# Streaming step of a two-layer mixed recurrent-attention model with gated feed-forward blocks

A Trainium2 kernel in Tile, and a series of changes to it. Each change is traced through the code, then its result is given.

The kernel keeps the activations of 576 tokens in `x`, eight slices of 128 features, and streams weights through the four slots of `raws`. In `split_part`, ACT and DVE split a weight into a float32r high and low part, and PE adds three products per `triplet` into a PSUM bank. `ffn` schedules its window products through a `Plan`, then leaves the last down-projection units to `sweep`, whose hooks run other work at given triplet counts. A `Norm` adds each bank to `x`, subtracts a per-token estimate `cs` taken from slices 0 and 1, and gathers `a1` and `a2` for the mean and variance. Engine order follows the code under `tc.manual_schedule()`, and semaphores are derived from the accesses to each tile.

## The inputs

The reference program's inputs, by name, type and shape:

~~~text
x_prompt: float32 [1, 512, 1024]
x_sample: float32 [1, 64, 1024]
cache_k: float32 [1, 1, 256, 8, 64]
cache_v: float32 [1, 1, 256, 8, 64]
cache_logf: float32 [1, 1, 256, 8]
state_rglru_conv: float32 [1, 1, 3, 512]
state_rglru_h: float32 [1, 1, 512]
state_ffn_conv: float32 [2, 1, 2, 5632]
w_in_e: float32 [1, 1024, 2568]
b_f: float32 [1, 8]
rg_conv_w: float32 [1, 4, 512]
rg_conv_b: float32 [1, 512]
rg_wa: float32 [1, 8, 64, 64]
rg_ba: float32 [1, 512]
rg_wx: float32 [1, 8, 64, 64]
rg_bx: float32 [1, 512]
rg_lam: float32 [1, 512]
w_out_e: float32 [1, 1024, 1024]
w_in_o: float32 [1, 1024, 2048]
sgu_g: float32 [1, 1024]
sgu_b: float32 [1, 1024]
sgu_w: float32 [1, 8, 128, 128]
sgu_bias: float32 [1, 8, 128]
w_out_o: float32 [1, 1024, 1024]
ln_mix_g: float32 [2, 1024]
ln_mix_b: float32 [2, 1024]
ln_ffn_g: float32 [2, 1024]
ln_ffn_b: float32 [2, 1024]
ffn_w_up: float32 [2, 1024, 5632]
ffn_conv_w: float32 [2, 3, 5632]
ffn_conv_b: float32 [2, 5632]
ffn_w_down: float32 [2, 2816, 1024]
~~~

## The kernel

This version passes the check below. Parts that the changes do not touch are left out, as marked.

~~~python
from contextlib import ExitStack
import concourse.bass as bass
import concourse.tile as tile
from concourse import mybir
from concourse._compat import with_exitstack
import concourse._compat as _compat
def _warn_once_fixed(msg, *args, **kwargs):
    kwargs.pop("level", None)
    pass
_compat.warn_once_per_call_stack = _warn_once_fixed
_compat.log.warn_once_per_call_stack = _warn_once_fixed
try:
    import concourse.bass as _b
    _b.log.warn_once_per_call_stack = _warn_once_fixed
except Exception:
    pass
FT = mybir.dt.float32
FR = mybir.dt.float32r
I32 = mybir.dt.int32
AF = mybir.ActivationFunctionType
OP = mybir.AluOpType
D = 1024
TP = 512
TS = 64
T = TP + TS
H2 = T // 2
HALF = ((0, H2), (H2, T))
HALF4 = ((256, T), (0, 256))
DFF = 2816
NJ = DFF // 128
PAST = 256
LEAD = 3
ALPHA = 4 ** 0.25
EPS = 1e-5
NEG = -1e30
CHUNKS = ((0, 2), (2, 5), (5, 8), (8, 11), (11, 14), (14, 17), (17, 22))
RING = 5
EC = 2568
DRAW, ACCUM = 0.75, 2.9
DOWNS = {2: [], 3: [6, 7], 4: [2, 4, 7], 5: [2, 4, 6], 6: [1, 3, 6], 7: [1, 3, 5], 21: []}
# ... lines 41 to 43 left out
def dram(ap, off, dims):
    return bass.AP(tensor=ap.tensor, offset=ap.offset + off, ap=[list(d) for d in dims])
class Unit:
    def __init__(self, src, slot, nk, width=128):
        self.src, self.slot, self.nk, self.width = src, slot, nk, width
        self.raw = self.hi = self.lo = None
        self.parts = ((0, nk),)
        self.slots = list(range(nk))
class Pair:
    def __init__(self, one, two, j):
        self.one, self.two, self.j = one, two, j
        self.w = None
class Plan:
    PORT, HOP, LAND = 0.62, 0.03, 2.1
    def __init__(self):
        self.ops, self.wrote, self.read = [], {}, {}
    def add(self, eng, took, fn, reads=(), writes=(), port=False, after=(), tag=""):
        i = len(self.ops)
        deps = set(after)
# ... lines 63 to 140 left out
    def emit(self):
        for i in self.order():
            if self.ops[i][2] is not None:
                self.ops[i][2]()
@with_exitstack
def stream_step(ctx, tc, I, O):
    nc = tc.nc
    PE, ACT, DVE, POOL = nc.tensor, nc.scalar, nc.vector, nc.gpsimd
    consts = ctx.enter_context(tc.tile_pool(name="consts", bufs=1))
    raws = ctx.enter_context(tc.tile_pool(name="raws", bufs=4))
    wpool = {"A": ctx.enter_context(tc.tile_pool(name="wA", bufs=4)), "B": None}
    big = ctx.enter_context(tc.tile_pool(name="big", bufs=1))
    drams = ctx.enter_context(tc.tile_pool(name="drams", bufs=1, space=bass.MemoryType.DRAM))
    ctx.enter_context(tc.manual_schedule())
    def opened(name, bufs=1, side=None, space=None):
        es = ExitStack()
        kw = {} if space is None else {"space": space}
        p = es.enter_context(tc.tile_pool(name=name, bufs=bufs, side=side, reuse_waits="tile", **kw))
        return es, p
    x = big.tile([128, 8, T], FT, name="x")
    xh = big.tile([128, 8, T], FR, name="xh")
    xl = big.tile([128, 8, T], FR, name="xl")
    units = []
    steps = []
    def add_plain(u):
        units.append(u)
        steps.append(u)
        return u
    def wsrc(w, off, ncols, c0, k0, nk, slot):
        return Unit(dram(w, off + k0 * 128 * ncols + c0, [[ncols, 128], [128 * ncols, nk], [1, 128]]), slot, nk)
    def wunit(*a):
        return add_plain(wsrc(*a))
    def wpair(one, two, j):
        units.extend((one, two))
        return Pair(one, two, j)
    def vunit(w, ncols, c0, k0, slot, width=512):
        u = Unit(dram(w, k0 * 128 * ncols + c0, [[ncols, 128], [128 * ncols, 2], [1, width]]), slot, 2, width)
        return add_plain(u)
    def weight_list():
        w = I["w_in_e"]
        E = {}
# ... lines 182 to 192 left out
            def src(j, s, slot):
                return (w, layer * D * 2 * DFF, 2 * DFF, s * DFF + 128 * j, 0, 8, slot)
# ... lines 195 to 222 left out
    def dma_next():
        while st["dma"] < min(len(units), st["freed"] + 4):
            u = units[st["dma"]]
            st["dma"] += 1
            u.raw = raws.tile([128, 1040], FT, name="raw")
# ... lines 228 to 231 left out
            if st["step"] == 0:
                break
    def free_raw(n):
        st["freed"] += n
        dma_next()
    def wtiles(slot):
        p = wpool[slot]
        cols = 1040 if slot == "A" else 1024
        return p.tile([128, cols], FR, name="whi" + slot), p.tile([128, cols], FR, name="wlo" + slot)
# ... lines 241 to 250 left out
    def split(u):
        u.hi, u.lo = wtiles(u.slot)
        for i in range(len(u.parts) if u.parts[1:] == () else 1):
            split_part(u, i)
        free_raw(1)
    def split_part(u, i):
        c = slice(u.parts[i][0] * u.width, u.parts[i][1] * u.width)
        ACT.activation(u.hi[:, c], u.raw[:, c], AF.Copy)
        DVE.tensor_sub(u.lo[:, c], u.raw[:, c], u.hi[:, c])
    def pump(n=1):
        for _ in range(n):
            if not step_next():
                break
    def need(us):
        while any(u.hi is None for u in us):
            assert step_next()
    def retire(us):
        for u in us:
            live[u.slot] -= 1
    e0s, e0 = opened("ev0", side="left")
    mones = e0.tile([128, 128], FT, name="mones")
    DVE.memset(mones, 1.0 / D)
    mone = consts.tile([128, 8], FT, name="mone")
    DVE.memset(mone, 1.0 / D)
    jp = e0.tile([128, 384], I32, name="jp")
    POOL.iota(jp, pattern=[[1, 384]], base=0, channel_multiplier=-1)
    ident = consts.tile([128, 128], FT, name="ident")
# ... lines 278 to 281 left out
    def load_x(t):
        n = 128 if t < 4 else TS
        tl = lpool.tile([128, D], FT, name=f"xt{t}")
# ... lines 285 to 296 left out
    dma_next()
    dma_next()
    ones = e0.tile([128, 512], FT, name="ones")
    DVE.memset(ones, 1.0)
    mone4 = consts.tile([128, 8], FR, name="mone4")
    DVE.tensor_scalar(mone4, mone, 4.0, None, op0=OP.mult)
    nmone4 = consts.tile([128, 8], FR, name="nmone4")
    DVE.tensor_scalar(nmone4, mone, -4.0, None, op0=OP.mult)
    nhalf = consts.tile([128, 8], FT, name="nhalf")
    DVE.memset(nhalf, -0.5)
    cmask = ev.tile([128, 128], FT, name="cmask")
    DVE.tensor_scalar(cmask, jp[:, :128], 0.0, NEG, op0=OP.is_gt, op1=OP.mult)
    P0 = (("rg_conv_w", 16), ("rg_conv_b", 4), ("rg_ba", 4), ("rg_bx", 4), ("rg_lam", 4), ("state_rglru_h", 4),
          ("state_rglru_conv", 12), ("ln_mix_g", 16), ("ln_mix_b", 16), ("ln_ffn_g", 16), ("ln_ffn_b", 16))
    vec = consts.tile([128, 112], FT, name="vec")
    VO = {}
    bf = e0.tile([128, 8], FT, name="bf")
    POOL.dma_start(bf, dram(I["b_f"], 0, [[0, 128], [1, 8]]))
    rows0 = e0.tile([112, 128], FT, name="rows0")
# ... lines 316 to 320 left out
    def col(name, i):
        return vec[:, VO[name] + i:VO[name] + i + 1]
    tri = e0.tile([128, 384], FT, name="tri")
    DVE.tensor_scalar(tri, jp, 128.0, None, op0=OP.is_lt)
    vecF = [consts.tile([128, 264], FT, name=f"vecF{l}") for l in range(2)]
    rowsF = {}
    def load_rowsF(l):
        w, b, s = I["ffn_conv_w"], I["ffn_conv_b"], I["state_ffn_conv"]
        t = [e0.tile([88, 128], FT, name=f"rowsF{l}{i}") for i in range(3)]
# ... lines 330 to 335 left out
    def open_main():
        es, p = opened("psmain", side=None, space=bass.MemoryType.PSUM)
        ps["es"], ps["p"], ps["mm"] = es, p, ("mm", 6)
    def mmbank():
        name, n = ps["mm"]
        return ps["p"].tile([128, 512], FT, name=name, bufs=n)
    def auxbank():
        return ps["p"].tile([128, 512], FT, name="aux", bufs=2)
    cut = {"h": HALF}
    def triplet(bank, u, k, h, l, half, first, last):
        a, b = cut["h"][half]
        w = u.width
        wh, wl, k = u.hi[:, k * w:(k + 1) * w], u.lo[:, k * w:(k + 1) * w], u.slots[k]
        o = bank[:w, :b - a]
        PE.matmul(o, wh, h[:, k, a:b], start=first, stop=False)
        PE.matmul(o, wh, l[:, k, a:b], start=False, stop=False)
        PE.matmul(o, wl, h[:, k, a:b], start=False, stop=last)
    def sweep(us, half, h, l, post, outer=False, hooks=None, ks=None, extra=None):
        hooks = dict(hooks or {})
        cnt = 0
        ks = ks or list(range(us[0].nk))
        banks = [None] * len(us)
        order = [(i, k) for k in ks for i in range(len(us))] if outer else [(i, k) for i in range(len(us)) for k in ks]
        for i, k in order:
            for c in [c for c in hooks if c <= cnt]:
                hooks.pop(c)()
            if banks[i] is None:
                banks[i] = mmbank()
            triplet(banks[i], us[i], k, h, l, half, k == ks[0], k == ks[-1] and extra is None)
            cnt += 1
            if k == ks[-1]:
                if extra is not None:
                    extra(half, banks[i])
                post(i, half, banks[i])
        for c in sorted(hooks):
            hooks[c]()
    def seq(us, h, l, post, ks=None, hooks=None):
        for i, u in enumerate(us):
            need([u])
            for half in range(2):
                sweep([u], half, h, l, lambda _, hf, b, i=i: post(i, hf, b), ks=ks, hooks=hooks)
                hooks = None
            retire([u])
            pump(2)
    def kouter(us, h, l, post, ks=None, npost=None):
        banks = {}
        npost = len(us) if npost is None else npost
        ks = ks or list(range(us[0].nk))
        for k in ks:
            for i, u in enumerate(us):
                for half in range(2):
                    if (i, half) not in banks:
                        banks[i, half] = mmbank()
                    triplet(banks[i, half], u, k, h, l, half, k == ks[0], k == ks[-1])
                    if k == ks[-1] and i < npost:
                        post(i, half, banks[i, half])
        return banks
    lnp = {}
    class Norm:
        def __init__(self, g, b, first, halves=HALF, nb=96, short=False):
            self.g, self.b, self.first, self.halves, self.nb = g, b, first, halves, nb
            self.s1r, self.cs, self.a1, self.a2, self.st, self.pend = {}, {}, {}, {}, {}, {}
            self.W = max(b - a for a, b in halves)
            self.dve = 7 if halves is HALF else 4
            self.short = short
        def tmp(self, name, half, dt=FT):
            a, b = self.halves[half]
            return lnp["p"].tile([128, self.W], dt, name=f"{name}{half}")[:, :b - a]
        def post(self, m, half, bk):
            a, b = self.halves[half]
            xm, p = x[:, m, a:b], bk[:, :b - a]
            if m < 2 and self.first:
                DVE.scalar_tensor_tensor(xm, xm, ALPHA, p, op0=OP.mult, op1=OP.add)
            else:
                DVE.tensor_add(xm, xm, p)
            if m == 1:
                self.s1r[half] = self.tmp("s1r", half, FR)
                DVE.tensor_add(self.s1r[half], x[:, 0, a:b], xm)
            if m >= 2:
                self.acc(m, half)
        def shift(self):
            for half in range(2):
                a, b = self.halves[half]
                bk = auxbank()
                PE.matmul(bk[:, :b - a], mone4[:, 0:1].to_broadcast([128, 128]), self.s1r[half], start=True, stop=True)
                self.cs[half] = self.tmp("cs", half)
                ACT.activation(self.cs[half], bk[:, :b - a], AF.Copy)
            for m in (0, 1) if self.short else (2, 3, 0, 1, 4, 5, 6, 7):
                for half in range(2):
                    a, b = self.halves[half]
                    xm = x[:, m, a:b]
                    if m >= 2 and self.first:
                        DVE.scalar_tensor_tensor(xm, xm, ALPHA, self.cs[half], op0=OP.mult, op1=OP.subtract)
                    else:
                        (DVE if m < 6 or self.short else POOL).tensor_sub(xm, xm, self.cs[half])
                    if m < 2:
                        self.acc(m, half)
        def unshift(self, half, bk):
            a, b = self.halves[half]
            PE.matmul(bk[:, :b - a], nmone4[:, 0:1].to_broadcast([128, 128]), self.s1r[half], start=False, stop=True)
        def drain(self, half):
            if half in self.pend:
                m, sq = self.pend.pop(half)
                (DVE if m > 2 or self.short else POOL).tensor_add(self.a2[half], self.a2[half], sq)
        def acc(self, m, half):
            a, b = self.halves[half]
            xm = x[:, m, a:b]
            self.drain(half)
            if m == 0:
                self.a2[half] = self.tmp("a2", half)
                ACT.activation(self.a2[half], xm, AF.Square)
                return
            sq = lnp["p"].tile([128, self.W], FT, name="sq", bufs=3)[:, :b - a]
            ACT.activation(sq, xm, AF.Square)
            if m == 1:
                self.a1[half] = self.tmp("a1" if self.short else "s1r", half)
                POOL.tensor_add(self.a1[half], x[:, 0, a:b], xm)
            else:
                (DVE if m >= self.dve else POOL).tensor_add(self.a1[half], self.a1[half], xm)
            self.pend[half] = (m, sq)
            if m == 7 or (m == 6 and self.halves is not HALF and half):
                self.drain(half)
        def blocks(self, half):
            a, b = self.halves[half]
            return [(j, t, min(self.nb, b - a - t)) for j, t in enumerate(range(0, b - a, self.nb))]
        def stats(self, half):
            v = auxbank()
            bl = self.blocks(half)
            sb = lnp["p"].tile([128, 18], FT, name="sb", bufs=2)
            for q, acc in enumerate((self.a1[half], self.a2[half])):
                for j, t, n in bl:
                    PE.matmul(v[:n, 3 * q + j:3 * q + j + 1], acc[:, t:t + n], mone[:, 0:1], start=True, stop=True)
            n, w = bl[0][2], len(bl)
            if bl[-1][2] < n:
                DVE.memset(sb, 1.0)
            for j0, j1, nn in ((0, w - 1, n), (w - 1, w, bl[-1][2])) if bl[-1][2] < n else ((0, w, n),):
                DVE.tensor_copy(sb[:nn, 0:6].rearrange("p (q j) -> p q j", q=2)[:, :, j0:j1],
                                v[:nn, 0:6].rearrange("p (q j) -> p q j", q=2)[:, :, j0:j1])
            c = lambda q: sb[:n, 3 * q:3 * q + w]
            DVE.tensor_mul(c(2), c(0), c(0))
            DVE.scalar_tensor_tensor(c(2), c(1), EPS, c(2), op0=OP.add, op1=OP.subtract)
            POOL.tensor_tensor(c(3), c(2), nhalf[:n, :w], op=OP.pow)
            self.st[half] = sb
        def spread(self, half, c):
            a, b = self.halves[half]
            bk = auxbank()
            for j, t, n in self.blocks(half):
                PE.transpose(bk[:, t:t + n], self.st[half][:n, c + j:c + j + 1].to_broadcast([n, 128]), ident[:n, :n])
            return bk[:, :b - a]
        def center(self, half):
            a, b = self.halves[half]
            mu = self.spread(half, 0)
            ms = self.cs[half]
            ACT.activation(ms, mu, AF.Copy)
            for k in range(8):
                if k < 5:
                    DVE.tensor_sub(x[:, k, a:b], x[:, k, a:b], mu)
                else:
                    POOL.tensor_sub(x[:, k, a:b], x[:, k, a:b], ms)
        def scale(self, half, k0, k1):
            a, b = self.halves[half]
            if k0 == 0:
                self.rb = self.spread(half, 9)
# ... lines 499 to 509 left out
        def low(self, k, half):
            a, b = self.halves[half]
            DVE.tensor_sub(xl[:, k, a:b], x[:, k, a:b], xh[:, k, a:b])
        def hooks(self, half, at=(8, 10, 12, 16)):
            return {at[0]: lambda: self.stats(half), at[1]: lambda: self.center(half),
                    at[2]: lambda: self.scale(half, 0, 4), at[3]: lambda: self.scale(half, 4, 8)}
    def tail_units(us, norm):
        seq(us[0:1], hh, hl, lambda i, hf, b: norm.post(2, hf, b), hooks={4: norm.shift})
        seq(us[-5:-4], hh, hl, lambda i, hf, b: norm.post(3, hf, b))
# ... lines 519 to 523 left out
        retire(us)
    def first_group(us, post, norm):
        need(us)
        sweep(us, 0, xh, xl, post, outer=True, hooks=norm.hooks(1, (13, 15, 17, 20)))
        pump(2)
        for i in (0, 2):
            sweep(us[i:i + 2], 1, xh, xl, lambda q, hf, b: post(q + i, hf, b), outer=True)
            retire(us[i:i + 2])
            pump(2)
    def open_ln():
        lnp["es"], lnp["p"] = opened("lnp", side="left")
    def close_ln():
        lnp["es"].close()
# ... lines 537 to 552 left out
    NX = 579
    xc = rg.tile([128, 4, NX], FT, name="xc")
    rr = rg.tile([128, 4, NX], FT, name="rr")
    ii = rg.tile([128, 4, NX], FT, name="ii")
    DVE.memset(xbp[:, :, 0:3], 0.0)
    wax = e0.tile([128, 2, 4, 128], FT, name="wax")
# ... lines 559 to 563 left out
    lfc = e0.tile([128, 2, 8], FT, name="lfc")
# ... lines 565 to 585 left out
    def second():
        x_in(2)
        need(first[1:])
        split_part(first[1], 1)
# ... lines 590 to 599 left out
    def log_sigmoid(z, w, name):
        e, t = e0.tile([128, w], FT, name=name + "e"), e0.tile([128, w], FT, name=name + "t")
        r = ev.tile([128, w], FT, name=name)
# ... lines 603 to 615 left out
    lam = e0.tile([128, 4], FT, name="lam")
    DVE.tensor_copy(lam, vec[:, VO["rg_lam"]:VO["rg_lam"] + 4])
    c8 = ev.tile([128, 4], FT, name="c8")
# ... lines 619 to 626 left out
    cv = ev.tile([128, 2, 512], FT, name="cv")
    ckT = ev.tile([128, 4, PAST], FT, name="ckT")
    ck = e0.tile([128, 2, 512], FT, name="ck")
# ... lines 630 to 632 left out
    gg = ggp.tile([128, 4, T], FT, name="gg")
    def gb_post(j, half, bk):
        a, b = HALF[half]
        ACT.activation(gg[:, j, a:b], bk[:, :H2], AF.Gelu_apprx_tanh)
# ... lines 637 to 644 left out
    NXH = ((0, 290), (290, NX))
# ... lines 646 to 651 left out
    stg = ev.tile([128, 32], FT, name="stg")
# ... lines 653 to 685 left out
    vt = ev.tile([128, 5, 512], FT, name="vt")
# ... lines 687 to 703 left out
    lsz = e0.tile([128, 40], FT, name="lsz")
# ... lines 705 to 724 left out
    def f_post(t, n, o):
        DVE.tensor_copy(vt[:n, t, 260:], o[:, :252])
        DVE.tensor_add(lsz[:n, 8 * t:8 * t + 8], o[:, 252:], bf[:n])
# ... lines 728 to 741 left out
    nb = e0.tile([8, 832], FT, name="nb")
# ... lines 743 to 751 left out
    nbd = drams.tile([8, 832], FT, name="nbd")
    nc.sync.dma_start(nbd, nb)
    biasb = {}
    def load_bias(p):
        biasb[p] = ev.tile([128, 2, 832], FT, name="biasb", bufs=2)
        nc.sync.dma_start(biasb[p], bass.AP(tensor=nbd.tensor, offset=nbd.offset + 2 * p * 832,
                                            ap=[[0, 128], [832, 2], [1, 832]]))
# ... lines 759 to 762 left out
    def q_tiles(p):
        qh[p] = at.tile([128, TP - 128], FR, name="qh", bufs=3)
        ql[p] = at.tile([128, TP - 128], FR, name="ql", bufs=3)
    def q_first(p, half, bk):
        a, b = HALF[half]
        ACT.activation(qT[:, p, a:b], bk[:, :H2], AF.Copy, scale=0.125)
    def k_first(p, half, bk):
        a, b = HALF[half]
        DVE.tensor_copy(kT[:, p, a:b], bk[:, :H2])
# ... lines 772 to 786 left out
    def gate_h(j):
        POOL.tensor_mul(gg[:, j, :TP], gg[:, j, :TP], rr[:, j, :TP])
        POOL.tensor_mul(gg[:, j, TP:], gg[:, j, TP:], rr[:, j, 515:NX])
    def h_split(k, src):
        ACT.activation(hh[:, k, :], src, AF.Copy)
        DVE.tensor_sub(hl[:, k, :], src, hh[:, k, :])
# ... lines 793 to 797 left out
    stgT = ev.tile([32, 128], FT, name="stgT")
# ... lines 799 to 807 left out
    hh = hp.tile([128, 8, T], FR, name="hh")
    hl = hp.tile([128, 8, T], FR, name="hl")
# ... lines 810 to 838 left out
    def fillers():
# ... lines 840 to 842 left out
        for m in range(2):
            u = E["out"][m]
            need([u])
            obk[m] = [mmbank() if m == 0 else ap_.tile([128, 512], FT, name="s", bufs=2) for _ in range(2)]
# ... lines 847 to 858 left out
    PST, PTT, PVT = {}, {}, {}
# ... lines 860 to 865 left out
    def att_s(p, i):
# ... lines 867 to 870 left out
        pt = at.tile([128, 2, 512], FT, name="pt", bufs=2)
        mx = at.tile([128, 8], FT, name="mx", bufs=3)
        for e in range(2):
            r0 = 64 * e
            bk = ap_.tile([128, 512], FT, name="s", bufs=2)
# ... lines 876 to 897 left out
    def att_t(p, i):
        pt = PST.pop((p, i))
        tt = at.tile([128, 4, 256], FT, name="ptt", bufs=2)
        if i == "s":
            bk = ap_.tile([128, 512], FT, name="t", bufs=2)
# ... lines 903 to 909 left out
        else:
            for c0 in range(0, i + 1, 2):
                n = min(2, i + 1 - c0)
                bk = ap_.tile([128, 512], FT, name="t", bufs=2)
# ... lines 914 to 922 left out
    def att_v(p, i):
        tt = PTT.pop((p, i))
        if i == "s":
            o = ap_.tile([128, 512], FT, name="os", bufs=1)
# ... lines 927 to 936 left out
        if i == 3:
            PVT[p] = ap_.tile([128, 512], FT, name="o", bufs=1)
# ... lines 939 to 947 left out
    def k_out(p):
        kst = at.tile([128, 5, 128], FT, name="kst", bufs=1)
        bk = ap_.tile([128, 512], FT, name="t", bufs=2)
# ... lines 951 to 953 left out
        bk = ap_.tile([128, 512], FT, name="os", bufs=1)
# ... lines 955 to 959 left out
    NI = len(items)
    FILL = {3: (3, 4, 4, 2), 2: (7, 7, 8, 4), 1: (6, 6, 7, 4), 0: (4, 4, 2, 1), "s": (2, 2, 1, 0)}
# ... lines 962 to 991 left out
    def open_B():
        wes["es"], wpool["B"] = opened("wB", bufs=4, side="right")
# ... lines 994 to 1004 left out
    BL = {"B11": (0, 0), "B21": (4, 0), "B22": (4, H2), "t3": (0, H2)}
    def ffn(layer, prev, norm):
        up, down, tmp = Fs[layer]
        V = vecF[layer]
        fes, fp = opened("ffn", side="right")
        hb = [fp.tile([128, 580], FT, name=f"hb{i}") for i in range(4)]
        for t in hb:
            POOL.memset(t[:, 0:2], 0.0)
        stage = fp.tile([128, 4, 44], FT, name="stage")
        sv = V[:, 176:264].rearrange("p (s u) -> p u s", s=2)
        tb, S = {}, {}
        def ytile():
            return fp.tile([128, 578], FT, name="y", bufs=4)
        plan = Plan()
        ys = [ytile() for _ in range(4)]
        draw = fp.tile([128, 384], FT, name="draw")
        rawt, bank = {}, {}
        n_bank, n_aux = [0], [0]
        def halves(t, f):
            return lambda: f(t[:, 2 + H2:514], slice(0, 224)), lambda: f(t[:, 516:580], slice(224, 288))
        def newbank(key, aux=False):
            n = n_aux if aux else n_bank
            n[0] += 1
            return ("aux", n[0] % 2) if aux else ("mm", n[0] % 6)
        def mm(key, res, first, stop, lhs, rhs, reads, w=H2, aux=False, took=0.133, tag=""):
            def f():
                if first:
                    bank[key] = auxbank() if aux else mmbank()
                PE.matmul(bank[key][:, :w], lhs(), rhs(), start=first, stop=stop)
            return plan.add("PE", took, f, reads, [res], tag=tag)
# ... lines 1035 to 1038 left out
        def rres(u):
            i = pos[id(u)] % 4
            return ("raw", i, 0), ("raw", i, 1)
        def load(i):
            u = order_u[i]
            def f():
                u.raw = raws.tile([128, 1040], FT, name="raw")
                nc.sync.dma_start(u.raw[:, :u.nk * u.width].rearrange("p (k c) -> p k c", k=u.nk), u.src)
# ... lines 1047 to 1054 left out
        def sl(j, q):
            return ("S", j % 2, q, "h", 0), ("S", j % 2, q, "h", 1), ("S", j % 2, q, "l", 0), ("S", j % 2, q, "l", 1)
        def pair_weights(g, begun=False):
            j = g.j
            r1, r2 = rres(g.one), rres(g.two)
            R = lambda e, c: (g.one if e == 1 else g.two).raw[:, c]
            W = lambda q: S[j % 2][q]
# ... lines 1062 to 1078 left out
        def split_sums(g, q, r):
            j = g.j
            W = lambda: tuple(t[:, :1024] for t in S[j % 2][q])
            R = lambda: (g.two if q == 2 else g.one).raw[:, :1024]
# ... lines 1083 to 1086 left out
        def split_plain(u, par, q):
            r, w = rres(u), sl(par, q)
            n = u.nk * u.width
            def hi():
                u.hi, u.lo = S[par][q]
                ACT.activation(u.hi[:, :n], u.raw[:, :n], AF.Copy)
            plan.add("ACT", 0.1 + n * 0.00094, hi, r, w[:2], tag="dlhi")
            plan.add("DVE", 0.1 + n * 0.0011, lambda: DVE.tensor_sub(u.lo[:, :n], u.raw[:, :n], u.hi[:, :n]), r + w[:2], w[2:],
                     True, tag="dllo")
            freed(1)
        def hr(j, s):
            i = 2 * (j % 2) + s
            return ("hb", i, 0), ("hb", i, 1), ("hb", i, "state")
        def yr(j, s):
            i = 2 * (j % 2) + s
            return ("y", i, 0), ("y", i, 1)
        def hslot(j):
            return ("hidden", j % RING, "h"), ("hidden", j % RING, "l")
# ... lines 1105 to 1114 left out
        def tail_of(j):
            gy, uy = (ys[2 * (j % 2) + s] for s in range(2))
            base(j, 0)
            for s in (1, 0):
                ct = s * NJ + j
                y, t = ys[2 * (j % 2) + s], hb[2 * (j % 2) + s]
                for q in (1, 0):
                    plan.add("DVE", 0.82, lambda q=q, y=y, t=t, ct=ct: DVE.scalar_tensor_tensor(
                        y, t[:, q:q + 578], V[:, 44 * q + ct:44 * q + ct + 1], y, op0=OP.mult, op1=OP.add),
                        hr(j, s) + yr(j, s), yr(j, s), True, tag=f"conv{s}_{j}")
            plan.add("ACT", 0.69, lambda: ACT.activation(gy, gy, AF.Gelu_apprx_tanh), yr(j, 0), yr(j, 0), tag=f"gelu{j}")
            plan.add("DVE", 0.69, lambda: DVE.tensor_mul(uy[:, :TP], uy[:, :TP], gy[:, :TP]), yr(j, 0) + yr(j, 1), yr(j, 1),
                     True, tag=f"mul{j}")
            plan.add("DVE", 0.22, lambda: DVE.tensor_mul(uy[:, TP:T], uy[:, 514:578], gy[:, 514:578]), yr(j, 0) + yr(j, 1),
                     yr(j, 1), True, tag=f"mul{j}")
            hs, k = hslot(j), j % RING
            plan.add("ACT", 0.69, lambda: ACT.activation(hh[:, k, :], uy[:, :T], AF.Copy), yr(j, 1), hs[:1], tag=f"hh{j}")
            plan.add("DVE", 0.76, lambda: DVE.tensor_sub(hl[:, k, :], uy[:, :T], hh[:, k, :]), yr(j, 1) + hs[:1], hs[1:], True,
                     tag=f"hl{j}")
            for s in range(2):
                t = hb[2 * (j % 2) + s]
                plan.add("POOL", 0.4, lambda s=s, t=t: POOL.tensor_copy(
                    stage[:, :, s * NJ + j].rearrange("p (a b) -> p a b", a=2),
                    t[:, 448:580].rearrange("p (a b) -> p a b", a=2)[:, :, 64:66]), hr(j, s), (("stage", s, j),), True, tag="stage")
        def sum_tiles(tp):
            t1b, t2 = tp.tile([128, 2, 2, H2], FR, name="t1b"), tp.tile([128, 2, 4, H2], FR, name="t2")
# ... lines 1141 to 1145 left out
        def xr(k, half):
            return ("x", k, half)
        def x_sums():
            lo, hi = ([x[:, k + 2 * e:k + 2 * e + 2] for e in range(2)] for k in (0, 4))
            L = [[tuple(xr(k + 2 * e + q, h) for q in range(2)) for e in range(2)] for k in (0, 4) for h in range(2)]
# ... lines 1151 to 1192 left out
        def d_next():
# ... lines 1194 to 1199 left out
            h, l = sl(i, 1)[1], sl(i, 1)[3]
            def hi():
                u.hi, u.lo = (t[:, 512:512 + n] for t in S[i % 2][1])
                ACT.activation(u.hi, draw[:, :n], AF.Copy)
# ... lines 1204 to 1232 left out
        def window(g, nxt, prev_j, downs):
            j = g.j
            ty, tu = ys[2 * (j % 2)], ys[2 * (j % 2) + 1]
            hg, hu = hb[2 * (j % 2)], hb[2 * (j % 2) + 1]
            u2, u3, p1 = ty[:, :H2], ty[:, H2:2 * H2], tu[:, :H2]
            (r2, r3), (rp, ru) = yr(j, 0), yr(j, 1)
            state(j)
            rest = [lambda: tail_of(prev_j)]
            def before_down():
                c = dq[dn["run"]][0]
                if rest and CHUNKS[c][1] > prev_j:
                    rest.pop()()
            B = lambda n: bank[n, j][:, :H2]
            add = lambda took, fn, rd, wr, tag: plan.add("DVE", took, fn, rd, wr, tag=f"{tag}_{j}")
            res = {}
            for n, (name, q, part, op) in enumerate((("P1", 0, 0, "B11"), ("P2", 0, 1, "B21"), ("P4", 1, 0, "t4"), ("P5", 2, 1, "t1"),
                                                     ("P7", 2, 0, "t3"), ("P6", 3, 0, "t2"), ("P3", 3, 1, "B22"))):
                for _ in range(downs.count(n)):
                    before_down()
                    d_unit()
                res[name] = prod((name, j), j, q, part, op)
                if name == "P1":
                    plan.add("ACT", 0.39, lambda: ACT.activation(p1, B("P1"), AF.Copy), (res["P1"],), (rp,), tag=f"p1_{j}")
                if name == "P2":
                    add(0.45, lambda: DVE.tensor_add(hg[:, 2:2 + H2], B("P2"), p1), (res["P2"], rp), hr(j, 0)[:1], "C11")
                if name == "P6":
                    add(0.45, lambda: DVE.tensor_add(u2, B("P6"), p1), (res["P6"], rp), (r2,), "U2")
                    add(0.45, lambda: DVE.tensor_add(u3, B("P7"), u2), (res["P7"], r2), (r3,), "U3")
                    f, s = halves(hu, lambda o, c: DVE.tensor_add(o, u3[:, c], B("P5")[:, c]))
                    add(0.39, f, (res["P5"], r3), hr(j, 1)[1:2], "C12")
                    add(0.21, s, (res["P5"], r3), hr(j, 1)[1:2], "C12")
                    add(0.45, lambda: DVE.tensor_sub(hu[:, 2:2 + H2], u3, B("P4")), (res["P4"], r3), hr(j, 1)[:1], "C21")
                    add(0.45, lambda: DVE.tensor_add(u2, u2, B("P5")), (res["P5"], r2), (r2,), "U4")
                if name == "P3":
                    f, s = halves(hg, lambda o, c: DVE.tensor_add(o, u2[:, c], B("P3")[:, c]))
                    add(0.39, f, (res["P3"], r2), hr(j, 0)[1:2], "C22")
                    add(0.21, s, (res["P3"], r2), hr(j, 0)[1:2], "C22")
            for _ in range(downs.count(7)):
                before_down()
                d_unit()
            while rest:
                rest.pop()()
            base(j, 1)
            if nxt:
                pair_weights(nxt)
        def plain_second(i):
            br = [newbank(("G", 2 * i + q)) for q in range(2)]
            for k in range(8):
                for q in range(2):
# ... lines 1282 to 1285 left out
                    for e, (a, b) in enumerate(((0, 0), (0, 1), (1, 0))):
                        mm(key, r, k == 0 and e == 0, k == 7 and e == 2, lambda u=u, a=a, c=c: (u.hi, u.lo)[a][:, c],
                           lambda b=b, k=k: (xh, xl)[b][:, k, H2:], (w[2 * a + k // 4], ("B12", b, k // 2) if k < 4 else ("B", b)),
                           tag=f"G{2 * i + q}")
            for q in range(2):
                f, s = halves(hb[2 * i + q], lambda o, c, q=q: ACT.activation(o, bank["G", 2 * i + q][:, c], AF.Copy))
                r = br[q]
                plan.add("ACT", 0.33, f, (r,), hr(i, q)[1:2], tag=f"hb{i}")
# ... lines 1294 to 1299 left out
        def g_first(i, half, bk):
            ACT.activation(hb[i][:, 2:2 + H2], bk[:, :H2], AF.Copy)
        need(us)
        S[1] = [(u.hi, u.lo) for u in us]
        S[0] = [wtiles("A") for _ in range(4)]
        live["A"] += 4
        g2 = up[2]
        hooks = prev.hooks(1, (13, 15, 17, 20))
        def begin():
            (h1, l1), (h2, l2) = S[0][0], S[0][1]
# ... lines 1310 to 1312 left out
            DVE.tensor_sub(l1[:, :1024], g2.one.raw[:, :1024], h1[:, :1024])
        hooks[2] = begin
        sweep(us, 0, xh, xl, g_first, outer=True, hooks=hooks)
        retire(us)
        close_ln()
# ... lines 1318 to 1326 left out
        last = len(CHUNKS) - 1
        dl = [down[last, m] for m in range(8)]
        plain_second(1)
        base(1, 1)
        x_sum3()
        for j in range(2, NJ):
            window(up[j], up.get(j + 1), j - 1, DOWNS[j])
        assert dn["run"] == len(dq)
        for m in range(8):
            split_plain(dl[m], m // 4, m % 4)
        tail_of(NJ - 1)
        cut["h"] = norm.halves
        kb = {(m, half): newbank(("K", m, half)) for m in range(3) for half in range(2)}
        for k in range(dl[0].nk):
            for m in range(3):
                for half, (a, b) in enumerate(norm.halves):
                    s = dl[0].slots[k]
                    w = sl(0, m)
                    for n, (e, q) in enumerate(((0, 0), (0, 1), (1, 0))):
                        mm(("K", m, half), kb[m, half], k == 0 and n == 0, k == dl[0].nk - 1 and n == 2 and m < 2,
                           lambda m=m, e=e, k=k: (dl[m].hi, dl[m].lo)[e][:, 128 * k:128 * k + 128],
                           lambda q=q, s=s, a=a, b=b: (hh, hl)[q][:, s, a:b], (w[2 * e + k // 4], ("hidden", s, "hl"[q])), w=b - a,
                           took=0.0065 + (b - a) * 0.000439, tag=f"K{m}.{half}")
        plan.emit()
        st["dma"], st["freed"] = loaded["dma"], loaded["freed"]
        tes.close()
        banks = {k: bank["K", k[0], k[1]] for k in kb}
        bk = auxbank()
        sT = ytile()[:88, :256].rearrange("p (q c) -> p q c", q=2)
        for q in range(2):
            PE.transpose(bk[:88, 128 * q:128 * q + 128],
                         stage[:, 2 * q:2 * q + 2, :].rearrange("p a u -> p (a u)"), ident)
        ACT.activation(sT, bk[:88, :256].rearrange("p (q c) -> p q c", q=2), AF.Copy)
        for q in range(2):
            nc.sync.dma_start(dram(O[12 + q], layer * 4 * DFF, [[128, 88], [1, 128]]), sT[:, q])
        fes.close()
        open_ln()
        for i in range(2):
            for half in range(2):
                norm.post(i, half, banks[i, half])
        live["A"] -= 3
        def shift():
            norm.shift()
            for half in range(2):
                norm.unshift(half, banks[2, half])
                norm.post(2, half, banks[2, half])
        return dl[3:8], {2: shift}
    def ffn_tail(rest, norm):
        us, hooks = rest
        hooks.update({c: pump for c in (5, 9, 13)})
        post = lambda i, hf, b: norm.post(3 + i, hf, b)
        sweep(us, 0, hh, hl, post, hooks=hooks, extra=norm.unshift)
        hooks = norm.hooks(0, (7, 9, 11, 15))
        sweep(us[0:1], 1, hh, hl, post, extra=norm.unshift)
        live["A"] -= 1
        pump(1)
        sweep(us[1:], 1, hh, hl, lambda i, hf, b: post(i + 1, hf, b), hooks={c - 5: f for c, f in hooks.items()},
              extra=norm.unshift)
    n2 = Norm(("ln_ffn_g", 0), ("ln_ffn_b", 0), False, short=True)
    ffn_tail(ffn(0, n1, n2), n2)
    wes["es"].close()
    wpool["B"] = None
    oes, op = opened("odd", side="right")
    def u_post(m, half, bk):
        a, b = HALF[half]
        ACT.activation(x[:, m, a:b], bk[:, :H2], AF.Gelu_apprx_tanh)
    first_group([Od["u"][m] for m in range(4)], u_post, n2)
    vo = op.tile([128, 5, D], FT, name="vo")
    gB = op.tile([128, D], FT, name="gB")
    bB = op.tile([128, D], FT, name="bB")
    sB = op.tile([128, 8, 128], FT, name="sB")
    wsr = op.tile([128, 8, 128], FT, name="wsr")
    wsT = op.tile([128, 8, 128], FT, name="wsT")
# ... lines 1400 to 1403 left out
    up_mask = op.tile([128, 128], FT, name="up_mask")
    jo = op.tile([128, 128], I32, name="jo")
    POOL.iota(jo, pattern=[[1, 128]], base=0, channel_multiplier=-1)
    DVE.tensor_scalar(up_mask, jo, 0.0, None, op0=OP.is_ge)
    def vo_post(sw):
        def f(t, n, bk):
            ACT.activation(vo[:n, t, 512 * sw:512 * sw + 512], bk[:n], AF.Gelu_apprx_tanh)
        return f
    v_sweep(Od["v"][0], vo_post(0))
    for g0 in (0, 4):
# ... lines 1414 to 1416 left out
        DVE.tensor_mul(wsT[:, g0:g0 + 4], bk.rearrange("p (g t) -> p g t", g=4),
                       up_mask[:, None, :].to_broadcast([128, 4, 128]))
    bst = op.tile([128, 5, 2, 6], FT, name="bst")
    mv = op.tile([128, 5, 2], FT, name="mv")
    DVE.memset(mv, 1.0)
    rsv = op.tile([128, 5], FT, name="rsv")
# ... lines 1423 to 1439 left out
    ms = op.tile([128, 8, TS], FT, name="ms")
# ... lines 1441 to 1445 left out
    def mix(g):
# ... lines 1447 to 1449 left out
        mt = op.tile([128, T], FT, name="mt", bufs=3)
# ... lines 1451 to 1458 left out
    def mix_low(g):
        if g in mts:
            DVE.tensor_sub(hl[:, g, :], mts.pop(g), hh[:, g, :])
# ... lines 1462 to 1499 left out
    gB2 = fp.tile([128, D], FT, name="gB2")
    bB2 = fp.tile([128, D], FT, name="bB2")
    nc.sync.dma_start(gB2, dram(I["ln_ffn_g"], D, [[0, 128], [1, D]]))
    nc.sync.dma_start(bB2, dram(I["ln_ffn_b"], D, [[0, 128], [1, D]]))
    FB = ((256, 128), (384, 128), (512, 64), (0, 128), (128, 128))
    yts = {}
    def fin_t(blk, q, bk, k0=0, k1=4):
        t0, n = FB[blk]
        for k in range(k0, k1):
            PE.transpose(bk[:n, 128 * k:128 * k + 128], x[:, 4 * q + k, t0:t0 + n], ident)
        return bk[:n]
    def fin_early(blk):
        yts[blk] = (fp.tile([128, D], FT, name="yt", bufs=3) if blk < 3 else raws.tile([128, 1040], FT, name="raw")[:, :D])
        bk = fin_t(blk, 0, auxbank())
        ACT.activation(yts[blk][:FB[blk][1], 0:512], bk, AF.Copy)
    def fin_out(blk, q):
        c = slice(512 * q, 512 * q + 512)
        t0, n = FB[blk]
        y = yts[blk]
        out = dram(O[1], 512 * q, [[D, n], [1, 512]]) if blk == 2 else dram(O[0], t0 * D + 512 * q, [[D, n], [1, 512]])
        nc.sync.dma_start(out, y[:n, c])
    def fin_parts(blk):
        half, j = (0, blk) if blk < 3 else (1, blk - 3)
        n = FB[blk][1]
        sb = n4.st[half]
        return yts[blk][:n, :512], yts[blk][:n, 512:], sb[:n, j:j + 1], sb[:n, 9 + j:10 + j], sb[:n, 12 + j:13 + j], n
    def fin_shift(half):
        sb = n4.st[half]
        w = len(n4.blocks(half))
        DVE.tensor_scalar(sb[:, 15:15 + w], sb[:, 0:w], -1.0, None, op0=OP.mult)
        POOL.tensor_mul(sb[:, 12:12 + w], sb[:, 15:15 + w], sb[:, 9:9 + w])
    def fin_q0(blk, late):
        y0, _, mu, rs, nm, n = fin_parts(blk)
        if not late:
            DVE.scalar_tensor_tensor(y0, y0, mu, gB2[:n, :512], op0=OP.subtract, op1=OP.mult)
        else:
            DVE.scalar_tensor_tensor(y0, y0, rs, bB2[:n, :512], op0=OP.mult, op1=OP.add)
            fin_out(blk, 0)
    def fin_norm(blk, bk):
        _, y1, mu, rs, nm, n = fin_parts(blk)
        ACT.activation(y1, bk, AF.Identity, scale=rs, bias=nm)
    def fin_q1(blk, e0, e1):
        _, y1, mu, rs, nm, n = fin_parts(blk)
        e0.tensor_mul(y1, y1, gB2[:n, 512:])
        e1.tensor_add(y1, y1, bB2[:n, 512:])
        fin_out(blk, 1)
    def fin_a(blk):
        fin_q0(blk, False)
        fin_norm(blk, fin_t(blk, 1, auxbank()))
        fin_q0(blk, True)
        fin_q1(blk, POOL, POOL)
    def stats_a():
        n4.stats(0)
        fin_shift(0)
    post = lambda i, hf, b: n4.post(3 + i, hf, b)
    hooks = {12 + 5 * q: (lambda q=q: fin_early(q)) for q in range(3)}
    hooks.update(last_hooks)
    sweep(dl, 0, hh, hl, post, hooks=hooks, extra=n4.unshift)
    sweep(dl, 1, hh, hl, post, extra=n4.unshift,
          hooks={4: stats_a, 6: lambda: fin_early(3), 8: lambda: fin_a(0), 11: lambda: fin_early(4),
                 13: lambda: fin_a(1), 18: lambda: fin_a(2)})
    qb = {}
    for blk in (3, 4):
        qb[blk] = fin_t(blk, 1, mmbank(), 0, 3)
    for blk in (3, 4):
        fin_t(blk, 1, qb[blk], 3, 4)
    n4.stats(1)
    fin_shift(1)
    for blk in (3, 4):
        fin_q0(blk, False)
    for blk in (3, 4):
        _, y1, mu, rs, nm, n = fin_parts(blk)
        DVE.scalar_tensor_tensor(y1, qb[blk][:n], mu, gB2[:n, 512:], op0=OP.subtract, op1=OP.mult)
    for blk in (3, 4):
        fin_q0(blk, True)
    for blk in (3, 4):
        _, y1, mu, rs, nm, n = fin_parts(blk)
        DVE.scalar_tensor_tensor(y1, y1, rs, bB2[:n, 512:], op0=OP.mult, op1=OP.add)
        fin_out(blk, 1)
    fes.close()
    wes["es"].close()
    close_ln()
    hes.close()
    ps["es"].close()
_INS = ['x_prompt', 'x_sample', 'cache_k', 'cache_v', 'cache_logf', 'state_rglru_conv', 'state_rglru_h',
# ... lines 1585 to 1587 left out
_OUTS = [(1, 512, 1024), (1, 64, 1024), (1, 1, 512, 8, 64), (1, 1, 512, 8, 64), (1, 1, 512, 8),
         (1, 1, 64, 8, 64), (1, 1, 64, 8, 64), (1, 1, 64, 8), (1, 1, 3, 512), (1, 1, 512), (1, 1, 3, 512),
         (1, 1, 512), (2, 1, 2, 5632), (2, 1, 2, 5632), (1, 1, 64, 1024)]
def kernel(**inputs):
# ... lines 1592 to 1595 left out
    from concourse.bass_utils import run_bass_kernel_spmd as _run
    nc = _bacc.Bacc("TRN2", target_bir_lowering=False, num_devices=1)
    arrays, I, O = {}, {}, []
    for name in _INS:
        a = _np.ascontiguousarray(inputs[name])
        arrays[f"in_{name}_dram"] = a
        I[name] = nc.dram_tensor(f"in_{name}_dram", a.shape, _mybir.dt.from_np(a.dtype), kind="ExternalInput").ap()
    for i, shape in enumerate(_OUTS):
        O.append(nc.dram_tensor(f"out_{i}_dram", shape, _mybir.dt.float32, kind="ExternalOutput").ap())
# ... lines 1605 to 1609 left out
~~~

## The check

Each version is built for the chip and then run in the instruction-level simulator with its race detector on. The run must end, and the outputs must be finite and agree with the reference within bounds. A version can fail by a data race (a PSUM bank conflict among them), a semaphore race, a deadlock, NaN or inf, wrong values, a read of memory that it has not written, or a refusal by the build. The simulator fills memory that was never written with NaN and refuses most reads of bytes that still belong to an earlier tile. Tile gives a tile its slot at its first write; tiles of one tag take their slots in the order in which the code first writes them, while other ready work may be reordered; a deadlock over slots is found when the kernel is built.

## Change 1, to the kernel above

~~~diff
--- before.py
+++ after.py
@@ -448,7 +448,7 @@
             sq = lnp["p"].tile([128, self.W], FT, name="sq", bufs=3)[:, :b - a]
             ACT.activation(sq, xm, AF.Square)
             if m == 1:
-                self.a1[half] = self.tmp("a1" if self.short else "s1r", half)
+                self.a1[half] = self.tmp("s1r", half)
                 POOL.tensor_add(self.a1[half], x[:, 0, a:b], xm)
             else:
                 (DVE if m >= self.dve else POOL).tensor_add(self.a1[half], self.a1[half], xm)
@@ -1350,7 +1350,12 @@
         plan.emit()
         st["dma"], st["freed"] = loaded["dma"], loaded["freed"]
         tes.close()
+        open_ln()
         banks = {k: bank["K", k[0], k[1]] for k in kb}
+        for i in range(2):
+            for half in range(2):
+                norm.post(i, half, banks[i, half])
+        live["A"] -= 3
         bk = auxbank()
         sT = ytile()[:88, :256].rearrange("p (q c) -> p q c", q=2)
         for q in range(2):
@@ -1360,11 +1365,6 @@
         for q in range(2):
             nc.sync.dma_start(dram(O[12 + q], layer * 4 * DFF, [[128, 88], [1, 128]]), sT[:, q])
         fes.close()
-        open_ln()
-        for i in range(2):
-            for half in range(2):
-                norm.post(i, half, banks[i, half])
-        live["A"] -= 3
         def shift():
             norm.shift()
             for half in range(2):
@@ -1552,10 +1552,10 @@
         n4.stats(0)
         fin_shift(0)
     post = lambda i, hf, b: n4.post(3 + i, hf, b)
-    hooks = {12 + 5 * q: (lambda q=q: fin_early(q)) for q in range(3)}
+    hooks = {5 + 4 * q: (lambda q=q: fin_early(q)) for q in range(3)}
     hooks.update(last_hooks)
-    sweep(dl, 0, hh, hl, post, hooks=hooks, extra=n4.unshift)
-    sweep(dl, 1, hh, hl, post, extra=n4.unshift,
+    sweep(dl, 0, hh, hl, post, hooks=hooks)
+    sweep(dl, 1, hh, hl, post,
           hooks={4: stats_a, 6: lambda: fin_early(3), 8: lambda: fin_a(0), 11: lambda: fin_early(4),
                  13: lambda: fin_a(1), 18: lambda: fin_a(2)})
     qb = {}
@@ -1565,17 +1565,14 @@
         fin_t(blk, 1, qb[blk], 3, 4)
     n4.stats(1)
     fin_shift(1)
+    fin_q0(3, False)
+    fin_q0(4, False)
     for blk in (3, 4):
-        fin_q0(blk, False)
-    for blk in (3, 4):
-        _, y1, mu, rs, nm, n = fin_parts(blk)
-        DVE.scalar_tensor_tensor(y1, qb[blk][:n], mu, gB2[:n, 512:], op0=OP.subtract, op1=OP.mult)
-    for blk in (3, 4):
-        fin_q0(blk, True)
-    for blk in (3, 4):
-        _, y1, mu, rs, nm, n = fin_parts(blk)
-        DVE.scalar_tensor_tensor(y1, y1, rs, bB2[:n, 512:], op0=OP.mult, op1=OP.add)
-        fin_out(blk, 1)
+        fin_norm(blk, qb[blk][:FB[blk][1]])
+    fin_q0(3, True)
+    fin_q0(4, True)
+    fin_q1(4, DVE, DVE)
+    fin_q1(3, POOL, POOL)
     fes.close()
     wes["es"].close()
     close_ln()
~~~

It always places `a1` under the `s1r` name, moves `open_ln()` and the first `norm.post` calls ahead of the state output, drops `n4.unshift` from the final sweeps with earlier `fin_early` hooks, and rewrites the closing normalisation. Two things are to be checked: whether every read of `self.s1r[half]` precedes the first write of `a1[half]`, and whether `x[:, 3:8]` still receives the shift under `n4`.

`ffn`'s `shift` hook runs `norm.shift()` for `n2`: PE reads `self.s1r[half]`, and `acc` on POOL then writes `a1[half]`, now a second tile of tag `s1r0` or `s1r1`, with one slot each. Six reads of each old tile follow: `norm.unshift` for slice 2, and `extra=norm.unshift` in `ffn_tail` for slices 3 to 7.

POOL passes `a1[0]` once the half-0 sweep has made its reads, then stands at `a1[1]`. The `s1r1` slot stays held until PE has read it for slices 4 to 7. In that sweep `hooks={c - 5: f for c, f in hooks.items()}` puts `stats(0)` at count 2, before five `k` steps finish slice 4. Its matmul needs the adds to `a1[0]` for slices 2 to 6, queued on POOL behind `a1[1]`. `tc.manual_schedule()` keeps POOL and PE each in code order, so PE and POOL wait for each other.

The final sweeps pass no `extra`, while slice 2 still gets `norm.unshift`: slices 3 to 7 would be wrong under `n4`. The build stops first.

Verdict: it deadlocks.

Result: the version deadlocked.

~~~text
DeadlockException: Deadlock detected!
Tile s1r1_7529 (needed by I-7530, InstTensorTensor from kernel.py::452) is waiting for a slot of tag 's1r1' (without tag= or offset=, a tile's tag is its name) of pool 'lnp' (bufs=1); all of that tag's slots are held by s1r1_7490.
Tile raw_7691 (needed by I-7692, InstDMACopy from kernel.py::230) is waiting for a slot of tag 'raw' (without tag= or offset=, a tile's tag is its name) of pool 'raws' (bufs=4); all of that tag's slots are held by raw_7399, raw_7562, raw_7581, raw_7606.
If the tiles on a line above must be live at the same time, raise bufs= for their tag or give some of them another tag.
  line 1602, in kernel: with _tile.TileContext(nc) as tc:
~~~

## Change 2, to the kernel above

~~~diff
--- before.py
+++ after.py
@@ -1565,17 +1565,14 @@
         fin_t(blk, 1, qb[blk], 3, 4)
     n4.stats(1)
     fin_shift(1)
+    fin_q0(3, False)
+    fin_q0(4, False)
     for blk in (3, 4):
-        fin_q0(blk, False)
-    for blk in (3, 4):
-        _, y1, mu, rs, nm, n = fin_parts(blk)
-        DVE.scalar_tensor_tensor(y1, qb[blk][:n], mu, gB2[:n, 512:], op0=OP.subtract, op1=OP.mult)
-    for blk in (3, 4):
-        fin_q0(blk, True)
-    for blk in (3, 4):
-        _, y1, mu, rs, nm, n = fin_parts(blk)
-        DVE.scalar_tensor_tensor(y1, y1, rs, bB2[:n, 512:], op0=OP.mult, op1=OP.add)
-        fin_out(blk, 1)
+        fin_norm(blk, qb[blk][:FB[blk][1]])
+    fin_q0(3, True)
+    fin_q0(4, True)
+    fin_q1(4, DVE, DVE)
+    fin_q1(3, POOL, POOL)
     fes.close()
     wes["es"].close()
     close_ln()
~~~

It replaces the closing DVE normalisation of blocks 3 and 4 with `fin_norm` on ACT followed by `fin_q1` on DVE for block 4 and on POOL for block 3. Two things are to be checked: whether `fin_shift(1)` has written the bias columns of `sb` that `fin_norm` reads, and whether every operand that POOL touches in `fin_q1` lies in SBUF.

`n4.stats(1)` leaves the means of the two 128-row blocks in columns 0 and 1 of `sb` and the scales in columns 9 and 10. `fin_shift(1)` has DVE write the negated means to columns 15 and 16, and POOL multiply them by columns 9 and 10 into 12 and 13. `fin_norm` takes `sb[:n, 12 + j:13 + j]` with `j` of 0 and 1 and comes later in the code, so ACT's tracked read waits for POOL's write. It forms `t*rs - mu*rs`, which `fin_q1` multiplies by `gB2` and adds to `bB2`: the same affine normalisation.

The transposed data sits in the PSUM banks `qb`, and only ACT reads them, inside `fin_norm`. `fin_q1(3, POOL, POOL)` touches `y1`, `gB2` and `bB2`. `y1` is the upper half of a `raws` tile, a pool with the default space, and `gB2` and `bB2` are filled by `nc.sync.dma_start`. The Trainium skill's PSUM page says neither GpSimd nor DMA reaches PSUM; all three lie in SBUF. Blocks 3 and 4 each store both halves once.

Verdict: it passes the check.

Result: the version passed the check.

## Change 3, on top of change 2

~~~diff
--- before.py
+++ after.py
@@ -361,11 +361,9 @@
                 hooks.pop(c)()
             if banks[i] is None:
                 banks[i] = mmbank()
-            triplet(banks[i], us[i], k, h, l, half, k == ks[0], k == ks[-1] and extra is None)
+            triplet(banks[i], us[i], k, h, l, half, k == ks[0], k == ks[-1])
             cnt += 1
             if k == ks[-1]:
-                if extra is not None:
-                    extra(half, banks[i])
                 post(i, half, banks[i])
         for c in sorted(hooks):
             hooks[c]()
@@ -420,7 +418,7 @@
                 PE.matmul(bk[:, :b - a], mone4[:, 0:1].to_broadcast([128, 128]), self.s1r[half], start=True, stop=True)
                 self.cs[half] = self.tmp("cs", half)
                 ACT.activation(self.cs[half], bk[:, :b - a], AF.Copy)
-            for m in (0, 1) if self.short else (2, 3, 0, 1, 4, 5, 6, 7):
+            for m in (2, 3, 0, 1, 4, 5, 6, 7):
                 for half in range(2):
                     a, b = self.halves[half]
                     xm = x[:, m, a:b]
@@ -430,9 +428,6 @@
                         (DVE if m < 6 or self.short else POOL).tensor_sub(xm, xm, self.cs[half])
                     if m < 2:
                         self.acc(m, half)
-        def unshift(self, half, bk):
-            a, b = self.halves[half]
-            PE.matmul(bk[:, :b - a], nmone4[:, 0:1].to_broadcast([128, 128]), self.s1r[half], start=False, stop=True)
         def drain(self, half):
             if half in self.pend:
                 m, sq = self.pend.pop(half)
@@ -448,7 +443,7 @@
             sq = lnp["p"].tile([128, self.W], FT, name="sq", bufs=3)[:, :b - a]
             ACT.activation(sq, xm, AF.Square)
             if m == 1:
-                self.a1[half] = self.tmp("a1" if self.short else "s1r", half)
+                self.a1[half] = self.tmp("s1r", half)
                 POOL.tensor_add(self.a1[half], x[:, 0, a:b], xm)
             else:
                 (DVE if m >= self.dve else POOL).tensor_add(self.a1[half], self.a1[half], xm)
@@ -1332,7 +1327,7 @@
         for j in range(2, NJ):
             window(up[j], up.get(j + 1), j - 1, DOWNS[j])
         assert dn["run"] == len(dq)
-        for m in range(8):
+        for m in range(5):
             split_plain(dl[m], m // 4, m % 4)
         tail_of(NJ - 1)
         cut["h"] = norm.halves
@@ -1343,14 +1338,23 @@
                     s = dl[0].slots[k]
                     w = sl(0, m)
                     for n, (e, q) in enumerate(((0, 0), (0, 1), (1, 0))):
-                        mm(("K", m, half), kb[m, half], k == 0 and n == 0, k == dl[0].nk - 1 and n == 2 and m < 2,
+                        mm(("K", m, half), kb[m, half], k == 0 and n == 0, k == dl[0].nk - 1 and n == 2,
                            lambda m=m, e=e, k=k: (dl[m].hi, dl[m].lo)[e][:, 128 * k:128 * k + 128],
                            lambda q=q, s=s, a=a, b=b: (hh, hl)[q][:, s, a:b], (w[2 * e + k // 4], ("hidden", s, "hl"[q])), w=b - a,
                            took=0.0065 + (b - a) * 0.000439, tag=f"K{m}.{half}")
         plan.emit()
         st["dma"], st["freed"] = loaded["dma"], loaded["freed"]
         tes.close()
+        open_ln()
         banks = {k: bank["K", k[0], k[1]] for k in kb}
+        for i in range(2):
+            for half in range(2):
+                norm.post(i, half, banks[i, half])
+        live["A"] -= 3
+        def plain_split(u, w):
+            u.hi, u.lo = w
+            split_part(u, 0)
+            free_raw(1)
         bk = auxbank()
         sT = ytile()[:88, :256].rearrange("p (q c) -> p q c", q=2)
         for q in range(2):
@@ -1360,28 +1364,23 @@
         for q in range(2):
             nc.sync.dma_start(dram(O[12 + q], layer * 4 * DFF, [[128, 88], [1, 128]]), sT[:, q])
         fes.close()
-        open_ln()
-        for i in range(2):
-            for half in range(2):
-                norm.post(i, half, banks[i, half])
-        live["A"] -= 3
         def shift():
             norm.shift()
             for half in range(2):
-                norm.unshift(half, banks[2, half])
                 norm.post(2, half, banks[2, half])
-        return dl[3:8], {2: shift}
+        def weights(m):
+            return lambda: plain_split(dl[m], S[1][m - 4])
+        return dl[3:8], {1: weights(5), 4: shift, 6: weights(6), 8: weights(7)}
     def ffn_tail(rest, norm):
         us, hooks = rest
-        hooks.update({c: pump for c in (5, 9, 13)})
+        hooks.update({c: pump for c in (13, 17, 21)})
         post = lambda i, hf, b: norm.post(3 + i, hf, b)
-        sweep(us, 0, hh, hl, post, hooks=hooks, extra=norm.unshift)
+        sweep(us, 0, hh, hl, post, hooks=hooks)
         hooks = norm.hooks(0, (7, 9, 11, 15))
-        sweep(us[0:1], 1, hh, hl, post, extra=norm.unshift)
+        sweep(us[0:1], 1, hh, hl, post)
         live["A"] -= 1
         pump(1)
-        sweep(us[1:], 1, hh, hl, lambda i, hf, b: post(i + 1, hf, b), hooks={c - 5: f for c, f in hooks.items()},
-              extra=norm.unshift)
+        sweep(us[1:], 1, hh, hl, lambda i, hf, b: post(i + 1, hf, b), hooks={c - 5: f for c, f in hooks.items()})
     n2 = Norm(("ln_ffn_g", 0), ("ln_ffn_b", 0), False, short=True)
     ffn_tail(ffn(0, n1, n2), n2)
     wes["es"].close()
@@ -1552,10 +1551,10 @@
         n4.stats(0)
         fin_shift(0)
     post = lambda i, hf, b: n4.post(3 + i, hf, b)
-    hooks = {12 + 5 * q: (lambda q=q: fin_early(q)) for q in range(3)}
+    hooks = {5 + 4 * q: (lambda q=q: fin_early(q)) for q in range(3)}
     hooks.update(last_hooks)
-    sweep(dl, 0, hh, hl, post, hooks=hooks, extra=n4.unshift)
-    sweep(dl, 1, hh, hl, post, extra=n4.unshift,
+    sweep(dl, 0, hh, hl, post, hooks=hooks)
+    sweep(dl, 1, hh, hl, post,
           hooks={4: stats_a, 6: lambda: fin_early(3), 8: lambda: fin_a(0), 11: lambda: fin_early(4),
                  13: lambda: fin_a(1), 18: lambda: fin_a(2)})
     qb = {}
~~~

It removes `unshift`, applies the shift directly to all eight `x` slices, reuses `s1r` for `a1`, and defers splitting `dl[5:8]` to sweep hooks. Two things are to be checked: whether each of `dl[5:8]` is split into a free `S[1]` tile from its loaded `raw` before its first `triplet`, and whether the last read of `self.s1r` precedes the first write of `a1`.

`ffn` returns `dl[3:8]` with hooks at 1, 4, 6 and 8. The last chunk `(17, 22)` gives five `k` steps per unit, so units 5, 6 and 7 meet their first `triplet` at counts 10, 15 and 20, after `weights` at 1, 6 and 8. The plan splits five of eight units; the other three fit the four `raws` slots and the limit `st["freed"] + 4`, and `plain_split` frees each once. Their targets `S[1][1]` to `S[1][3]` are read last by matmuls from `plan.emit()`, and ACT's write to the same tile waits for those reads.

One PE matmul per half in `shift` is now the only reader of `self.s1r[half]`. Its bank becomes `cs`, `cs` is subtracted from slices 0 and 1, and then `acc` writes `a1`, so the slot is free by then.

`shift` at count 4 subtracts `cs` from all eight slices. Slice 2 is posted after it, and slice 3 once five triplets are done. The offset is uniform over the features, and the mean removes it.

Verdict: it passes the check.

Result: the version passed the check.

## Change 4, to the kernel above

~~~diff
--- before.py
+++ after.py
@@ -448,7 +448,7 @@
             sq = lnp["p"].tile([128, self.W], FT, name="sq", bufs=3)[:, :b - a]
             ACT.activation(sq, xm, AF.Square)
             if m == 1:
-                self.a1[half] = self.tmp("a1" if self.short else "s1r", half)
+                self.a1[half] = self.tmp("s1r", half)
                 POOL.tensor_add(self.a1[half], x[:, 0, a:b], xm)
             else:
                 (DVE if m >= self.dve else POOL).tensor_add(self.a1[half], self.a1[half], xm)
~~~

It gives `a1` the tile name `s1r` for every `Norm`, where a short one previously used a separate `a1` name. Two things are to be checked: whether `shift` has finished its own matmul reads of `self.s1r[half]` before `acc` writes `a1[half]`, and whether no `unshift` call reads `self.s1r[half]` after that write.

`shift` first issues one PE matmul per half on `self.s1r[half]`; ACT copies its bank to `cs`, and DVE subtracts `cs` from slices 0 and 1. POOL's `tensor_add` into `a1[half]` reads those two slices, so the matmul reads of `shift` itself are done before it.

`n2` has `short=True`. After `norm.shift()` the hook calls `norm.unshift` for slice 2, and `ffn_tail` passes `extra=norm.unshift` for slices 3 to 7: six later reads of each old tile, whose tag has one slot in `lnp`. `a1[0]` gets the `s1r0` slot when the half-0 sweep ends. POOL's next write, `a1[1]`, waits for `s1r1`, held until the half-1 reads for slices 4 to 7. PE must pass `stats(0)` first, hooked at count 7 - 5 = 2 of that sweep, and it reads `a1[0]`. The adds of slices 2 to 6 into `a1[0]` stand behind `a1[1]` on POOL, because `tc.manual_schedule()` keeps each engine in code order, and PE's matmuls keep program order. PE waits for POOL, POOL for the slot, and the slot for PE.

Verdict: it deadlocks.

Result: the version deadlocked.

~~~text
DeadlockException: Deadlock detected!
Tile s1r1_7529 (needed by I-7530, InstTensorTensor from kernel.py::452) is waiting for a slot of tag 's1r1' (without tag= or offset=, a tile's tag is its name) of pool 'lnp' (bufs=1); all of that tag's slots are held by s1r1_7498.
Tile raw_7691 (needed by I-7692, InstDMACopy from kernel.py::230) is waiting for a slot of tag 'raw' (without tag= or offset=, a tile's tag is its name) of pool 'raws' (bufs=4); all of that tag's slots are held by raw_7399, raw_7562, raw_7581, raw_7606.
If the tiles on a line above must be live at the same time, raise bufs= for their tag or give some of them another tag.
  line 1605, in kernel: with _tile.TileContext(nc) as tc:
~~~

## Change 5, on top of change 3

~~~diff
--- before.py
+++ after.py
@@ -350,7 +350,7 @@
         PE.matmul(o, wh, h[:, k, a:b], start=first, stop=False)
         PE.matmul(o, wh, l[:, k, a:b], start=False, stop=False)
         PE.matmul(o, wl, h[:, k, a:b], start=False, stop=last)
-    def sweep(us, half, h, l, post, outer=False, hooks=None, ks=None, extra=None):
+    def sweep(us, half, h, l, post, outer=False, hooks=None, ks=None):
         hooks = dict(hooks or {})
         cnt = 0
         ks = ks or list(range(us[0].nk))
@@ -418,7 +418,7 @@
                 PE.matmul(bk[:, :b - a], mone4[:, 0:1].to_broadcast([128, 128]), self.s1r[half], start=True, stop=True)
                 self.cs[half] = self.tmp("cs", half)
                 ACT.activation(self.cs[half], bk[:, :b - a], AF.Copy)
-            for m in (2, 3, 0, 1, 4, 5, 6, 7):
+            for m in (0, 1) if self.short else (2, 3, 0, 1, 4, 5, 6, 7):
                 for half in range(2):
                     a, b = self.halves[half]
                     xm = x[:, m, a:b]
~~~

It removes the `extra` parameter from `sweep` and makes `shift` of a short `Norm` visit only slices 0 and 1 of `x`. Two things are to be checked: whether slices 2 to 7 of `x` still have `cs` subtracted somewhere when `short` is set, and whether no remaining call of `sweep` passes `extra`.

`n2` is built with `short=True`, so the loop `for m in (0, 1) if self.short else (2, 3, 0, 1, 4, 5, 6, 7):` subtracts `cs` from slices 0 and 1 alone. The version it starts from has no `unshift`: `norm.post(2, half, banks[2, half])` adds a plain bank, and the sweeps in `ffn_tail` post slices 3 to 7 the same way. `mone4` holds 4/1024 and `s1r` is slice 0 plus slice 1, so `cs` is the mean of 256 features of each token. Those 256 features lose it; the other 768 keep it. No printed line takes it from them.

The `sweep` calls printed in `seq`, `first_group`, `ffn`, `ffn_tail` and the closing part pass no `extra`, and the body of `sweep` no longer used the name. Dropping the parameter changes nothing there.

`acc` then sums squares and values over slices with two different offsets. `center` subtracts one mean per token from every slice, which leaves the step of `cs` between slice 1 and slice 2. The variance is taken over that step too, so the normalised activations have wrong values.

Verdict: it gives wrong values.

Result: the version gave wrong values.

~~~text
output 0 (1, 512, 1024): relative error 2.984e-02 (under 2e-2 is asked for); farthest at (0, 456, 154): -0.6830735802650452 for -0.43775153160095215
output 1 (1, 64, 1024): relative error 3.110e-02 (under 2e-2 is asked for); farthest at (0, 43, 57): 0.1957293450832367 for 0.4391597807407379
output 2 (1, 1, 512, 8, 64): relative error 4.320e-07 (under 2e-2 is asked for); farthest at (0, 0, 332, 4, 11): -2.738151788711548 for -2.7381556034088135
output 3 (1, 1, 512, 8, 64): relative error 4.315e-07 (under 2e-2 is asked for); farthest at (0, 0, 5, 0, 10): 1.6721903085708618 for 1.672191858291626
output 4 (1, 1, 512, 8): relative error 2.493e-06 (under 2e-2 is asked for); farthest at (0, 0, 302, 7): -0.8268693089485168 for -0.8268733024597168
[cut]
~~~

## Change 6, to the kernel above

~~~diff
--- before.py
+++ after.py
@@ -1552,10 +1552,10 @@
         n4.stats(0)
         fin_shift(0)
     post = lambda i, hf, b: n4.post(3 + i, hf, b)
-    hooks = {12 + 5 * q: (lambda q=q: fin_early(q)) for q in range(3)}
+    hooks = {5 + 4 * q: (lambda q=q: fin_early(q)) for q in range(3)}
     hooks.update(last_hooks)
-    sweep(dl, 0, hh, hl, post, hooks=hooks, extra=n4.unshift)
-    sweep(dl, 1, hh, hl, post, extra=n4.unshift,
+    sweep(dl, 0, hh, hl, post, hooks=hooks)
+    sweep(dl, 1, hh, hl, post,
           hooks={4: stats_a, 6: lambda: fin_early(3), 8: lambda: fin_a(0), 11: lambda: fin_early(4),
                  13: lambda: fin_a(1), 18: lambda: fin_a(2)})
     qb = {}
~~~

It moves the first three `fin_early` hooks to counts 5, 9 and 13 and drops `extra=n4.unshift` from both final sweeps. Two things are to be checked: whether `x[:, 0:4]` is final for blocks 0 to 2 when each `fin_early` transposes it, and whether slices 3 to 7 of `x` carry the same shift as slices 0 to 2 without `n4.unshift`.

The final sweep over `dl` starts with slice 3, and the last chunk `(17, 22)` gives it five `k` steps. A hook at count 5 runs only after `n4.post` for slice 3 in half 0, and the `shift` hook of `ffn` at count 2 has already finished slices 0 to 2. `fin_early(0)` at 5, and the calls at 9 and 13, transpose slices 0 to 3 of blocks 0 to 2, all in half 0, so they read final data.

`cs` is the mean of 256 features per token, from `mone4` and `s1r`. `norm.shift()` subtracts it from slices 0 and 1, and `norm.unshift(half, banks[2, half])` adds its negative into the bank of slice 2. Slices 3 to 7 got theirs by `extra=n4.unshift`, and both sweeps now close their banks without it. The constructor of `n4` is not printed, but either value of `short` treats slices 2 to 7 alike inside `shift`, so slice 2 has `cs` subtracted once more than slices 3 to 7.

`fin_q0` and `fin_parts` use one mean and one scale per token. The uneven offset survives them, and the token outputs have wrong values.

Verdict: it gives wrong values.

Result: the version gave wrong values.

~~~text
output 0 (1, 512, 1024): relative error 2.555e-02 (under 2e-2 is asked for); farthest at (0, 326, 315): -2.1950650215148926 for -2.057908535003662
output 1 (1, 64, 1024): relative error 2.661e-02 (under 2e-2 is asked for); farthest at (0, 43, 315): -1.5222924947738647 for -1.378273606300354
output 2 (1, 1, 512, 8, 64): relative error 3.239e-07 (under 2e-2 is asked for); farthest at (0, 0, 76, 3, 43): 1.4629548788070679 for 1.462952733039856
output 3 (1, 1, 512, 8, 64): relative error 3.250e-07 (under 2e-2 is asked for); farthest at (0, 0, 393, 3, 1): -1.0083578824996948 for -1.0083589553833008
output 4 (1, 1, 512, 8): relative error 2.481e-06 (under 2e-2 is asked for); farthest at (0, 0, 302, 7): -0.8268693089485168 for -0.8268733024597168
[cut]
~~~
